# A change to a kernel

A Trainium2 kernel in raw Bass. Each change is traced through the code before it is run; then its result is given, and at the end why.

## The inputs

From the reference program:

~~~python
D_MODEL = 1024
BATCH = 1
SEQ = 256
DEPTH = 1
CTX_LEN = 256
GRID_W = 64
HEAD_DIM = 64
GQA_HEADS = 8
GQA_KV_HEADS = 2
GQA_GROUP = GQA_HEADS // GQA_KV_HEADS
DIFF_HEADS = 4
DIFF_V_DIM = 2 * HEAD_DIM
MIX_WIDTH = GQA_HEADS * HEAD_DIM + DIFF_HEADS * DIFF_V_DIM
A_Q_COLS = GQA_HEADS * HEAD_DIM
A_KV_COLS = GQA_KV_HEADS * HEAD_DIM
B_QK_COLS = DIFF_HEADS * 2 * HEAD_DIM
B_V_COLS = DIFF_HEADS * DIFF_V_DIM
QKV_COLS = A_Q_COLS + 2 * A_KV_COLS + 2 * B_QK_COLS + B_V_COLS
Q_BLOCK = 128
ROPE_THETA = 10000.0
N_EXPERTS = 32
TOP_K = 4
D_FF = D_MODEL
SWIGLU_ALPHA = 1.702
SWIGLU_LIMIT = 7.0
EXPERT_BLOCK = 128
N_MOD = 6
EPS = 1e-6
DEPTH_2 = 2
N_MIXERS = 2
N_RET = (DEPTH_2 + 1) // 2
N_S5 = DEPTH_2 // 2
RET_HEADS = 4
RET_DK = D_MODEL // RET_HEADS
RET_DV = 2 * RET_DK
RET_QK = RET_HEADS * RET_DK
RET_V = RET_HEADS * RET_DV
RET_PROJ = 2 * RET_QK + 2 * RET_V
RET_CHUNK = 128
ROPE_BASE = 10000.0
S5_GROUP = 16
S5_GROUPS = D_MODEL // S5_GROUP
S5_STATE = 64
def setup_inputs(seed=0):
    out = dict(first_inputs(seed))
    for name, value in second_inputs(seed + 1).items():
        if name != "x":
            out[name + "_2"] = value
    return out
def setup_inputs(seed=0):
    import zlib
    import numpy as np
    out = dict(_drawn_inputs(seed))
    spreads = {}
    factors = {'g_attn': 3.538,
     'gqa_q_norm': 8.0,
     'gqa_k_norm': 8.0,
     'b_router': 3.978,
     'b_in': 8.0,
     'b_out': 8.0,
     's5_lam_re_2': 64.0,
     's5_log_dt_2': 16.211,
     's5_b_re_2': 25.743,
     's5_b_im_2': 24.979,
     's5_c_re_2': 23.706,
     's5_c_im_2': 28.024,
     'ffn_conv_b_2': 5.172,
     'final_norm_g_2': 7.944,
     'diff_subln': 3.825,
     's5_lam_im_2': 5.839}
    for name, (base, spread) in spreads.items():
        noise = np.random.default_rng([zlib.crc32(name.encode()), seed]).standard_normal(out[name].shape)
        drawn = base * np.exp(spread * noise) if base else spread * noise
        out[name] = __import__('jax').numpy.asarray(drawn.astype(out[name].dtype))
    for name, factor in factors.items():
        out[name] = (out[name] * factor).astype(out[name].dtype)
    return out
~~~

## The kernel

This version passes the check below. Parts that the changes do not touch are left out, as marked.

~~~python
from contextlib import ExitStack
import numpy as np
import concourse.bass as bass
from concourse import mybir
F32 = mybir.dt.float32
I32 = mybir.dt.int32
U32 = mybir.dt.uint32
ALU = mybir.AluOpType
ACT = mybir.ActivationFunctionType
AX_X = mybir.AxisListType.X
P = 128
T = 256
TT = T // P
D = 1024
KD = D // P
# ... lines 16 to 21 left out
ATT_SCALE = HD ** -0.5
LAMBDA_INIT = 0.2
E = 32
TOP_K = 4
# ... lines 26 to 38 left out
ALPHA = 1.702
# ... lines 40 to 42 left out
EARLY_ROUT = 2
FF = 2816
KF = FF // P
# ... lines 46 to 51 left out
S5_PARTS = 4
# ... lines 53 to 60 left out
RING = 6
SLAB = 4096
BANK = 512
ARENA = 17040
# ... lines 65 to 77 left out
CONST = {}
# ... lines 79 to 89 left out
def constants():
    c = np.zeros((P, N_CONST), np.float32)
    def put(name, a):
        at, width = CONST[name]
# ... lines 94 to 99 left out
    for d in range(P):
        first = d % 32 < 16
# ... lines 102 to 120 left out
    lag = t[None, None, :] - (p[:, None, None] + P * np.arange(2)[None, :, None])
# ... lines 122 to 131 left out
MOD_KEYS = ([("ada", s) for s in range(12)] + [("ada2", 0, s) for s in range(12)]
            + [("ada2", 1, s) for s in (0, 1, 2, 3, 4, 5, 10, 11, 6, 7, 8, 9)])
MOD_NUMBER = {key: n for n, key in enumerate(MOD_KEYS)}
GROUP_END = [4, 8, 12, 16, 19, 24, 26, 32, 36]
ROWS_BANK = [4, None, 7, 0, 1, 7, 5, 4, 6]
GAP_KEYS = MOD_KEYS[19:24]
# ... lines 138 to 143 stand in the diff
    return group, n - (GROUP_END[group - 1] if group else 0)
def attention_slabs():
    keys = iter(MOD_KEYS[12:19])
    steps = [[next(keys) for _ in range(n)] for n in STEP_SLABS]
    assert next(keys, None) is None
# ... lines 149 to 154 left out
def retention_steps():
# ... lines 156 to 159 left out
            steps += [("rvar", h - 1)]
        if h + 2 < RET_HEADS:
            steps += [("rs", h + 2)]
# ... lines 163 to 169 stand in the diff
        turn.update(among=banks, next=0)
    def chunk(*keys):
        for k in keys:
            assert k not in chunks
            chunks[k] = len(chunks)
            b = turn["among"][turn["next"] % len(turn["among"])]
            bank[k], use[k] = b, uses[b]
            uses[b] += 1
            turn["next"] += 1
    def slab(key, n):
# ... lines 180 to 185 stand in the diff
    chunk(("cols", 0))
    chunk(("qa", 0), ("norm", 0), ("qa", 1))
    slabs["qa"] = len(chunks)
    slab("kva", 2)
    for key in SUMMED[:2]:
        slab(key, 0)
    slab("qb", 2)
    for key in SUMMED[2:4]:
        slab(key, 0)
    slab("kb", 4)
    for key in SUMMED[4:SUMMED_1]:
# ... lines 197 to 200 left out
    rope_uses = list(uses)
# ... lines 202 to 206 left out
        for key in ATT_SLABS[t]:
# ... lines 208 to 215 left out
    for key in GAP_KEYS[:2]:
# ... lines 217 to 219 left out
    for key in GAP_KEYS[2:]:
# ... lines 221 to 225 left out
    before_loop = len(slabs)
    chunk(("norm", 3))
    for key in MOD_KEYS[24:26]:
# ... lines 229 to 236 left out
        for key in SUMMED[SUMMED_1 + 2 * s:SUMMED_1 + 2 * s + 2]:
# ... lines 238 to 240 left out
    for step in RET_STEPS:
        if step[0] not in ("rout", "sums"):
            chunk(step)
    for s in range(4):
        slab(("rout", s), 0 if s < EARLY_ROUT else 1)
    def ffn(layer):
        if layer == 0:
            slab(MOD_KEYS[32], 0)
        chunk(("norm", 5 + 2 * layer))
        if layer == 0:
# ... lines 251 to 261 stand in the diff
        slab(("s5in", s), 2)
    chunk(*(("s5y", part) for part in range(S5_PARTS)))
    y_banks = [bank[("s5y", part)] for part in range(S5_PARTS)]
    take_turns(y_banks[0], 4, 5, y_banks[1])
    for s in range(2):
        slab(("glu", s), 2)
    take_turns(y_banks[2], y_banks[3], y_banks[0], y_banks[1])
    for s in range(2, 4):
# ... lines 270 to 278 stand in the diff
MOE_0 = SLABS_1 - EARLY_SLABS
def slot_at(n):
    return (n + 1) % RING
def places():
    slot, full, freed = {}, {}, {}
    loads = [0] * RING
    for n in range(SLABS_1 + MOE_SLABS):
        loads[slot_at(n)] += 1
        if n < SLABS_1:
            slot[SLAB_KEYS[n]], full[SLAB_KEYS[n]] = slot_at(n), 16 * loads[slot_at(n)]
    for _, j in HELD_SLABS:
        loads[slot_at(MOE_0 + j)] -= 1
    queue = [(slot_at(MOE_0 + n), None) for n in range(RING)]
    held = []
    for key in SLAB_KEYS[SLABS_1:]:
        if key == ("up", 0, 2):
# ... lines 295 to 301 stand in the diff
        queue.append((at, key))
    return slot, full, freed, [at for at, _ in held]
SLOT, FULL, FREED, HELD = places()
class Steps:
    def __init__(self, eng, sem, base=0):
        self.eng, self.sem, self.base, self.n = eng, sem, base, 0
    def mark(self, ins):
        ins.then_inc(self.sem, 1)
        self.n += 1
    def link(self, ins):
        self.mark(ins)
        self.eng.wait_ge(self.sem, self.base + self.n)
def transformer_blocks_kernel(nc, small, const, xT, cT, pos, w_ada, w_qkv, w_o, w_router, w_in,
# ... lines 315 to 317 left out
    with ctx:
        def sb(name, shape, dt=F32):
            return ctx.enter_context(nc.sbuf_tensor(name, shape, dt))
        def sem(name):
            return ctx.enter_context(nc.semaphore(name))
        ring = sb("ring", [P, RING, SLAB])
# ... lines 324 to 326 left out
        sq = sb("sq", [P, KD, T])
# ... lines 328 to 331 left out
        tiny = sb("tiny", [P, 640])
# ... lines 333 to 335 left out
        arena = sb("arena", [P, ARENA])
        psum = ctx.enter_context(nc.psum_tensor("psum", [P, 8, BANK], F32))
# ... lines 338 to 340 left out
        def sml(name):
            at, width = SMALL[name]
            return smalls[:, at:at + width]
        def flat(ap):
            return ap.rearrange("p a b -> p (a b)")
# ... lines 346 to 389 left out
        bias = cut(2, 16)
# ... lines 391 to 403 left out
        gate = cut(TT, E)
        slot_of = cut(TT, E)
        gates_t = cut(T)
        order = cut(E).bitcast(I32)
# ... lines 408 to 418 left out
        at = KD * T + TT * D + KD * T + KD * P
# ... lines 420 to 424 left out
        h2 = cut(KD, T)
# ... lines 426 to 439 left out
        spare = consts[:, CONST["rope_perm"][0]:CONST["rope_perm"][0] + 1024]
# ... lines 441 to 443 left out
        val = cut(KF, T)
        after_val = cut.at
        conv = after_decay[:, 0:4 * T].rearrange("p (a b) -> p a b", b=2 * T)
        conv_t = after_decay[:, 4 * T:8 * T].rearrange("p (a b) -> p a b", b=2 * T)
# ... lines 448 to 467 left out
        held = [ring[:, at, :] for at in HELD]
# ... lines 469 to 471 left out
        at = CONST["rope_perm"][0]
        assert CONST["fold"][0] - at >= 1024
        spare = consts[:, at:at + 1024]
        c_t = [spare[:, 512 * n:512 * n + 512].rearrange("p (a b) -> p a b", b=GROUP) for n in range(2)]
        b_block = after_decay.rearrange("p (c u n) -> p c u n", c=2, n=32)
        tab_t, tab_u = spare[:, 0:BANK], spare[:, BANK:2 * BANK]
        in_frame = spare.rearrange("p (c u t) -> p c u t", c=2, t=S5_CHUNKS)
        scanned = after_decay[:, 0:1024].rearrange("p (c u t) -> p c u t", c=2, t=S5_CHUNKS)
# ... lines 480 to 485 stand in the diff
        eye32 = tiny[:, 168:168 + E]
        pow_t, pow_u = tiny[:, 540:572], tiny[:, 604:636]
        d_lag = tiny[:, 572:604]
# ... lines 489 to 505 left out
        ring_full = [sem(f"ring_full{i}") for i in range(RING)]
# ... lines 507 to 523 left out
        h_ready = sem("h_ready")
# ... lines 525 to 563 left out
        rout_ready = sem("rout_ready")
        rout_added = sem("rout_added")
        val_ready = sem("val_ready")
        conv_start = sem("conv_start")
# ... lines 568 to 573 stand in the diff
        s5_ab = sem("s5_ab")
        s5_b_turned = sem("s5_b_turned")
        s5_b_copied = sem("s5_b_copied")
        s5_b_powers = sem("s5_b_powers")
# ... lines 578 to 598 left out
        dve_step = sem("dve_step")
        act_step = sem("act_step")
        pool_step = sem("pool_step")
        class ExpertSems:
            def __init__(self):
# ... lines 604 to 616 left out
                self.act_ready = sem("expert_act_ready")
# ... lines 618 to 623 left out
        def source(key):
            kind, s = (key, 0) if isinstance(key, str) else (key[0], key[-1])
# ... lines 626 to 656 left out
        def slab(key):
            return in_ring(SLOT[key], source(key))
        def bank(key):
            return psum[:, BANK_OF[key], :]
        def half(key, m):
            return psum[:, BANK_OF[key], T * m:T * m + T]
        def two(ap):
            return ap.rearrange("p (a b) -> p a b", a=2)
        def over_tiles(ap, n):
            return ap.unsqueeze(1).to_broadcast([P, n, ap.shape[-1]])
        def read_ready(eng, key):
            eng.wait_ge(acc_ready, CHUNK[key] + 1)
        def read_done(ins, key):
# ... lines 670 to 675 stand in the diff
        def slab_left(eng, key):
            if key in SUMMED:
                eng.wait_ge(mod_summed, SUMMED.index(key) + 1)
# ... lines 679 to 682 left out
            else:
                eng.wait_ge(acc_ready, SLABS[key])
# ... lines 685 to 697 left out
        NORMS = {
# ... lines 699 to 708 left out
        H_BASE = {1: 0, 0: 8, 2: 16, 3: 24, 5: 32, 6: 40, 7: 48}
# ... lines 710 to 731 left out
        def _(sp):
# ... lines 733 to 736 left out
            def load_slot(at, src):
                out = ring[:, at, :] if len(src.shape) == 2 else in_ring(at, src)
                sp.dma_start(out, src).then_inc(ring_full[at], 16)
# ... lines 740 to 816 left out
            with sp.If(n_jobs > 0):
                with sp.Fori(0, n_jobs) as i:
                    job = sp.value_load(jobs[0:1, bass.ds(i, 1)], min_val=0, max_val=(BLOCKS - 1) * E)
                    for j in range(6):
# ... lines 821 to 823 left out
                        sp.dma_start(ring[:, slot_at(MOE_0 + j), :], src).then_inc(again_full[j], 16)
# ... lines 825 to 841 left out
        def _(pe):
            order = {"next": 0, "loop": False}
            def begin(key):
                c = CHUNK[key]
                assert c == order["next"], (key, c, order["next"])
                order["next"] += 1
                if USE[key]:
                    pe.wait_ge(acc_free[BANK_OF[key]], USE[key])
            def end(ins):
                ins.then_inc(acc_ready, 1)
            def arrived(key):
                pe.wait_ge(ring_full[SLOT[key]], FULL[key])
            def features(key, rhs, per_chunk, k_tiles=KD, m_tiles=4, first=None, within=None):
                arrived(key)
                w = slab(key)
                for m in range(m_tiles):
# ... lines 858 to 862 left out
                    width = BANK // per_chunk
                    for k in range(k_tiles):
                        if m == 0 and first:
                            first(k)
                        r = rhs(k)
                        n, at = r.shape[-1], (m % per_chunk) * width
                        ins = nc.tensor.matmul(bank(c)[:, at:at + n], w[:, k, m * P:m * P + P], r,
# ... lines 870 to 875 stand in the diff
                    begin((key, first_chunk + t))
                    for k in range(KD):
                        ins = nc.tensor.matmul(bank((key, first_chunk + t))[:, 0:width], lhs(k, t),
                                               w[:, k, at:at + width], start=(k == 0), stop=(k == KD - 1))
                    end(ins)
            def norm(i):
                begin(("norm", i))
# ... lines 883 to 890 left out
            def h_tiles(i):
                return lambda k: pe.wait_ge(h_ready, H_BASE[i] + k + 1)
            def modulation_rows(key):
                group, s = group_of(key)
                last = MOD_NUMBER[key] + 1 == GROUP_END[group]
# ... lines 896 to 939 left out
            pe.wait_ge(h_ready, 16)
# ... lines 941 to 1126 left out
            nc.tensor.matmul(b[:, 0:E], con("before"), mask[:, 0, :], start=True, stop=True)
            nc.tensor.matmul(b[:, E:2 * E], con("ones"), mask[:, 0, :], start=True, stop=False)
            nc.tensor.matmul(b[:, E:2 * E], con("before"), mask[:, 1, :], start=False, stop=True)
# ... lines 1130 to 1160 left out
            def experts(s, halves, i, full, tile, first=False, wide=False, last_pair=False):
# ... lines 1162 to 1165 left out
                def rows(j, act, k_tiles, n_slabs, banks, j0):
# ... lines 1167 to 1172 left out
                    last = j - j0 == n_slabs - 1
                    order = [(kk, p) for kk in range(k_tiles) for p in banks]
# ... lines 1175 to 1192 left out
                def up(j):
                    rows(j, x_e, UP_TILES, 4, TURNS, 0)
                def down(j):
# ... lines 1196 to 1254 left out
            def pair_full(i):
                def full(j):
# ... lines 1257 to 1259 left out
                    else:
                        held = [h for h in HELD_SLABS if h < (i, j)]
                        pe.wait_ge(ring_full[slot_at(MOE_0 + j)], 32 * i + 16 * loads_of(j, held))
# ... lines 1263 to 1271 left out
            def loop_full(i):
                return lambda j: pe.wait_ge(ring_full[slot_at(MOE_0 + j)], i * 32 + 16 * loads_of(j, HELD_SLABS))
# ... lines 1274 to 1313 left out
            for step in RET_STEPS:
                kind, h = step[0], step[1]
# ... lines 1316 to 1372 left out
            def sum_k():
                pe.wait_ge(s5_c_powers, 1)
                pe.wait_ge(s5_g_copied, 4)
                for j in range(8):
                    for c in range(2):
                        for q in range(4):
                            ins = nc.tensor.matmul(psum[32 * q:32 * q + 32, 4 + j // 4, P * (j % 4):P * (j % 4) + P],
# ... lines 1380 to 1385 stand in the diff
                    modulation_rows(MOD_KEYS[32])
                if layer:
                    copied(pe, (("glu", 1), 0))
                    keep_busy(6)
                norm(5 + 2 * layer)
                if layer:
                    keep_busy(8)
                if layer == 0:
                    turn_b()
# ... lines 1395 to 1400 stand in the diff
                        modulation_cols(8)
                    if layer == 0 and 4 <= s < 8:
# ... lines 1403 to 1409 stand in the diff
            def chunk_inputs(part):
                copied(pe, (("s5in", part // 2), part % 2))
                if part == 0:
                    pe.wait_ge(s5_u_copied, 1)
# ... lines 1414 to 1498 left out
        def _(act):
# ... lines 1500 to 1508 left out
            def norm(i, begun=0):
# ... lines 1510 to 1515 left out
                if i < 2:
                    nc.scalar.activation(sq[:], src[:], ACT.Square).then_inc(squares_ready, 1)
# ... lines 1518 to 1531 left out
            def guesses(pairs, n, signal):
                done = ln_of(signal)
                for out, src in pairs:
                    nc.scalar.activation(out, src, ACT.Ln, scale=1.0 / n, bias=con("eps")).then_inc(done, 1)
# ... lines 1536 to 1545 left out
            def scale_and_shift(i):
                _, out, row, shift = NORMS[i]
                act.wait_ge(affine_ready, AFFINE[i])
                for k in range(KD):
                    act.wait_ge(normed_ready, 4 * norm_turn(i) + k // 2 + 1)
                    nc.scalar.activation(out[:, k, :], out[:, k, :], ACT.Identity,
                                         scale=aff[:, row, k:k + 1], bias=shift[:, k:k + 1]
# ... lines 1553 to 1603 left out
            def probabilities(u):
# ... lines 1605 to 1607 left out
                nc.scalar.activation(probs[:, u % 4, :], psum[:, 4 + u % 2, :], ACT.Exp,
                                     bias=soft[:, u, 0:1], scale=ATT_SCALE, accum_out=soft[:, u, 1:2]
# ... lines 1610 to 1665 left out
            def copy_bank(s, out, src, signal):
                nc.scalar.activation(out, src, ACT.Copy).then_inc(signal, 1)
# ... lines 1668 to 1673 left out
            def experts(s, halves, i, last=False):
# ... lines 1675 to 1681 left out
                for n in range(2):
                    act.wait_ge(s.glu_ready, i * 2 + n + 1)
                    half_of = slice(4 * n, 4 * n + 4)
                    nc.scalar.activation(tanh_of(n, width), glu[:, half_of, 0:width], ACT.Tanh,
                                         scale=ALPHA / 2).then_inc(s.tanh_ready, 1)
# ... lines 1687 to 1708 left out
            nc.scalar.activation(rstd[:, 2, :], rstd[:, 2, :], ACT.Exp, scale=-0.5).then_inc(guess_ready, 1)
# ... lines 1710 to 1714 left out
            for s in range(4):
                for t in range(TT):
# ... lines 1717 to 1721 left out
                    own.link(nc.scalar.activation(v_mean[:, 8 + n:9 + n], v_mean[:, n:n + 1], ACT.Copy,
                                                  scale=-1.0 / BANK))
                    nc.scalar.activation(v_of_head, v_of_head, ACT.Identity, bias=v_mean[:, 8 + n:9 + n]
                                         ).then_inc(v_centered, 1)
                if s == 0:
                    act.wait_ge(s5_dt, 1)
                    nc.scalar.activation(s5[:, 0, :], sml("log_dt"), ACT.Exp).then_inc(s5_exp, 1)
# ... lines 1729 to 1735 left out
            for s in range(4):
                for c in range(2):
# ... lines 1738 to 1744 left out
                    nc.scalar.activation(rot[:, n % 2, :], bank(key), ACT.Tanh, scale=0.5).then_inc(ret_tanh, 1)
            nc.scalar.preload_act_table_set(LN_AND_EXP)
            act.wait_ge(ret_gate, 8)
            for step in RET_STEPS:
                kind, h = step[0], step[1]
                if kind == "sums":
                    copy_rows(7)
                elif kind == "ro":
# ... lines 1753 to 1756 left out
                    nc.scalar.activation(flat(sq[:, 2 * c:2 * c + 2, :]), bank(step), ACT.Square).then_inc(ret_sq, 1)
# ... lines 1758 to 1766 left out
            def copy_k():
                act.wait_ge(s5_zeroed, 1)
                act.wait_ge(s5_k_summed, 1)
                for q in range(4):
                    src = flat(psum[32 * q:32 * q + 32, 4:6, :]).rearrange("p (j n) -> p j n", n=P)
                    for lag in range(LAG):
# ... lines 1773 to 1781 stand in the diff
                        ins = nc.scalar.activation(flat(b_turned[:, c]), psum[:, 4 + c, :], ACT.Copy)
                    ins.then_inc(s5_b_copied, 1)
                    copy_rows(8)
                w = sml("conv_w").rearrange("p (l c k) -> p l c k", l=2, c=3)[:, layer]
                b = sml("conv_b").rearrange("p (l k) -> p l k", l=2)[:, layer]
                for s in range(11):
                    for c in range(2):
# ... lines 1789 to 1795 left out
                        if m >= 2:
                            act.wait_ge(act_ready, 11 * layer + m - 1)
                        for a in range(2):
                            k = 2 * m + a
                            ins = nc.scalar.activation(conv[:, m % 2, a * T:a * T + T], half(key, a), ACT.Identity,
                                                       scale=w[:, 2, k:k + 1], bias=b[:, k:k + 1])
                            ins.then_inc(conv_start, 1)
# ... lines 1803 to 1813 left out
            def tanh(layer, m):
                act.wait_ge(conv_ready, 11 * layer + m + 1)
                nc.scalar.activation(conv_t[:, m % 2, :], conv[:, m % 2, :], ACT.Tanh, scale=0.5
                                     ).then_inc(conv_tanh, 1)
# ... lines 1818 to 1846 left out
            for part in range(S5_PARTS):
                act.wait_ge(s5_gelu_in, part + 1)
                nc.scalar.activation(y_of(part), y_of(part), ACT.Tanh, scale=GELU_C).then_inc(s5_gelu_t, 1)
# ... lines 1850 to 1852 left out
            act.wait_ge(s5_y_even, S5_PARTS)
            act.wait_ge(s5_y_odd, S5_PARTS)
# ... lines 1855 to 1871 left out
        def _(dve):
# ... lines 1873 to 1882 left out
            def add_squares(i):
                def add(a, b):
                    return V.tensor_tensor(a, a, b, ALU.add)
# ... lines 1886 to 1893 left out
                add(sq[:, 0, :], sq[:, 1, :]).then_inc(squares_summed, 1)
            def norm(i):
                src, out, row, _ = NORMS[i]
# ... lines 1897 to 2065 left out
            keys = [("wo0", 0), ("wo0", 1), ("wo1", 0), ("wo1", 1)]
# ... lines 2067 to 2324 left out
            for n, (name, dst) in enumerate((("rq", rq), ("rk", rk))):
                for h in range(RET_HEADS):
# ... lines 2327 to 2331 left out
                    dve.wait_ge(dve_step, own.n)
# ... lines 2333 to 2335 left out
                    dve.wait_ge(dve_step, own.n)
# ... lines 2337 to 2341 left out
            V.memset(tiny[:, 639:640], 0.0).then_inc(s5_dt, 1)
# ... lines 2343 to 2380 left out
            V.memset(tiny[:, 639:640], 0.0).then_inc(s5_ab, 1)
            sum_modulation(SUMMED_1 + 4, len(SUMMED))
            for s in range(4):
                for c in range(2):
# ... lines 2385 to 2392 left out
                    V.memset(tiny[:, 499:500], 0.0).then_inc(ret_gate, 1)
            dve.wait_ge(decay_in, 16)
            for step in RET_STEPS:
                kind, h = step[0], step[1]
                key = step
                if kind == "cols":
                    modulation(h)
                    copied(dve, key)
                    dve.wait_ge(dve_step, own.n)
                    V.tensor_scalar(aff[:, 5, :], mod2[:, 1, 8:16], 1.0, None, ALU.add).then_inc(affine_ready, 1)
                elif kind == "rs":
# ... lines 2404 to 2412 left out
                    dve.wait_ge(dve_step, own.n)
# ... lines 2414 to 2442 left out
            keys = [(("rout", s), 0) for s in range(EARLY_ROUT, 4)]
            for s, key in enumerate(keys):
                if s == 1:
                    add_squares(5)
                add_to_x(key, 2 * (EARLY_ROUT + s), mod2[:, 0, 16:24])
# ... lines 2448 to 2455 stand in the diff
                    V.tensor_scalar(aff[:, 6, :], mod2[:, 1, 32:40], 1.0, None, ALU.add).then_inc(affine_ready, 1)
                w = sml("conv_w").rearrange("p (l c k) -> p l c k", l=2, c=3)[:, layer]
                for m in range(11):
                    n = m + 11
                    key = (("up", layer, n // 2), n % 2)
                    dve.wait_ge(conv_start, 22 * layer + 2 * m + 2)
                    ps = two(bank(key))
                    cv = two(conv[:, m % 2, :])
                    for lag in (1, 2):
# ... lines 2465 to 2473 left out
                        if lag == 1:
                            dve.wait_ge(dve_step, own.n)
                    dve.wait_ge(dve_step, own.n)
                    copied(dve, key)
                    V.memset(tiny[:, 499:500], 0.0).then_inc(conv_ready, 1)
# ... lines 2479 to 2484 stand in the diff
                        add_squares(6 + 2 * layer)
                    add_to_x(key, s, mod2[:, layer, 40:48], n=1)
                x_complete(keys)
            def finish(layer, m):
                dve.wait_ge(conv_tanh, 11 * layer + m + 1)
                t, cv = conv_t[:, m % 2, :], conv[:, m % 2, :]
# ... lines 2491 to 2494 left out
                V.scalar_tensor_tensor(out=v, in0=t, scalar=0.5, in1=v, op0=ALU.mult, op1=ALU.mult
                                       ).then_inc(act_ready, 1)
                dve.wait_ge(act_ready, 11 * layer + m + 1)
# ... lines 2498 to 2514 left out
            def to_frame(part):
# ... lines 2516 to 2520 left out
                dve.wait_ge(dve_step, own.n)
# ... lines 2522 to 2527 left out
                dve.wait_ge(dve_step, own.n)
# ... lines 2529 to 2540 left out
                V.scalar_tensor_tensor(out=y, in0=y, scalar=1.0, in1=bank(("s5y", part)), op0=ALU.add, op1=ALU.mult
                                       ).then_inc(s5_gelu_in, 1)
# ... lines 2543 to 2560 left out
            dve.wait_ge(s5_y_even, S5_PARTS)
            dve.wait_ge(s5_y_odd, S5_PARTS)
# ... lines 2563 to 2579 left out
            dve.wait_ge(dve_step, own.n)
# ... lines 2581 to 2584 left out
        def _(pool):
            own = Steps(pool, pool_step)
            G = nc.gpsimd
# ... lines 2588 to 2591 left out
            def load_held(n, pieces):
                i, j = HELD_SLABS[n]
                src = up_tiles(2 * i + j % 2, j)
                for kk, at, out in pieces:
                    at += 2 * D * kk
                    pool.dma_start(out, src[:, at:at + out.shape[1]]).then_inc(held_in[n], 16)
# ... lines 2598 to 2600 left out
            pool.dma_start(flat(early_w), up_tiles(0, 2)).then_inc(early_in, 16)
# ... lines 2602 to 2613 left out
            G.tensor_copy(rk[:, 0, :], rot[:, 0, 0:T].bitcast(I32)).then_inc(pos_ready, 1)
            pool.wait_ge(ret_qk, 8)
            for h in range(RET_HEADS):
# ... lines 2617 to 2619 left out
                G.tensor_tensor(ret_sums, sq[:, 0:2, :], sq[:, 2:4, :], ALU.add).then_inc(ret_sq_paired, 1)
# ... lines 2621 to 2648 left out
            for n in range(2):
# ... lines 2650 to 2658 left out
                G.memset(tiny[:, 638:639], 0.0).then_inc(s5_b_powers, 1)
# ... lines 2660 to 2664 left out
            for lag in range(LAG):
# ... lines 2666 to 2668 left out
                if lag == 0:
                    pool.wait_ge(s5_g_turned, 4)
                    G.memset(s5_k[:], 0.0).then_inc(s5_zeroed, 1)
# ... lines 2672 to 2704 left out
            G.memset(tab_t[:, 0:1], 0.0).then_inc(s5_table, 1)
            pool.wait_ge(s5_table, 1)
            pool.wait_ge(act_ready, 11)
            in_blocks(b_block, b_turned, 0)
            pool.wait_ge(pool_step, own.n)
            G.memset(tiny[:, 638:639], 0.0).then_inc(s5_c_powers, 1)
# ... lines 2711 to 2717 left out
            G.memset(tiny[:, 638:639], 0.0).then_inc(s5_decay, 1)
# ... lines 2719 to 2725 left out
            G.memset(tiny[:, 638:639], 0.0).then_inc(s5_k_ready, 1)
            for part in range(S5_PARTS):
                pool.wait_ge(s5_gelu, part + 1)
                for lag in (1, 3):
                    for q in range(4):
                        ins = G.tensor_copy(
# ... lines 2732 to 2737 stand in the diff
    a = {k: np.asarray(v) for k, v in inputs.items()}
    def columns(v):
        return v.reshape(-1, P).T
# ... lines 2741 to 2793 left out
~~~

## The check

Each version is built for the chip and then run in the instruction-level simulator with its race detector on. The run must end, and the outputs must be finite and agree with the reference within bounds. A version can fail by a data race, a semaphore race, a deadlock, NaN or inf, wrong values, a read of memory that it has not written, or a refusal by the build. The simulator fills memory that was never written with NaN and refuses most reads of bytes that still belong to an earlier tile.

## Change 1, to the kernel above

~~~diff
--- before.py
+++ after.py
@@ -138,6 +138,14 @@
 SUMMED = MOD_KEYS[4:12] + MOD_KEYS[26:32]
 SUMMED_1 = 8
 FIRST_ROWS = 4
+PRODUCTS = {1: ("A11", "B11"), 2: ("A12", "B21"), 3: ("S4", "B22"), 4: ("A22", "T4"), 5: ("S1", "T1"),
+            6: ("S2", "T2"), 7: ("S3", "T3")}
+SEVEN = (1, 6, 7, 5, 2, 4, 3)
+SEVEN_FIRST = (1, 5, 6, 7, 2, 4, 3)
+SUM_NUMBER = {"S3": 1, "S1": 2, "S2": 3, "S4": 4}
+SEVEN_UP = (1,)
+SEVEN_DOWN = ()
+GATE_PAIRS = {layer: [0] + [m for s in range(6, 11) for m in (2 * s - 10, 2 * s - 11)] for layer in SEVEN_UP}
 def group_of(key):
     n = MOD_NUMBER[key]
     group = next(g for g, end in enumerate(GROUP_END) if n < end)
@@ -163,7 +171,7 @@
     return steps + [("cols", 7), ("rout", 0), ("rvar", RET_HEADS - 1), ("rout", 1)]
 RET_STEPS = retention_steps()
 def plan():
-    chunks, slabs, bank, use = {}, {}, {}, {}
+    chunks, slabs, bank, use, units = {}, {}, {}, {}, {}
     uses = [0] * 6
     turn = {"among": (0, 1, 2, 3), "next": 0}
     def take_turns(*banks):
@@ -180,6 +188,11 @@
         for i in range(n):
             chunk((key, i))
         slabs[key] = len(chunks)
+    def seven(keys, order=SEVEN):
+        units[keys[0]] = len(units), order
+        chunk(*((keys[0], p) for p in order))
+        for key in keys:
+            slabs[key] = len(chunks)
     chunk(("norm", 1))
     for key in MOD_KEYS[:4]:
         slab(key, 0)
@@ -251,11 +264,18 @@
             for key in MOD_KEYS[33:]:
                 slab(key, 0)
         for s in range(11):
-            slab(("up", layer, s), 2)
+            if layer in SEVEN_UP:
+                seven([("up", layer, s)], SEVEN if s else SEVEN_FIRST)
+            else:
+                slab(("up", layer, s), 2)
             if layer == 0 and s == 0:
                 chunk(("cols", 8))
-        for s in range(8):
-            slab(("down", layer, s), 1)
+        for s in range(0, 8, 2):
+            if layer in SEVEN_DOWN:
+                seven([("down", layer, s), ("down", layer, s + 1)])
+            else:
+                slab(("down", layer, s), 1)
+                slab(("down", layer, s + 1), 1)
     ffn(0)
     chunk(("norm", 6))
     for s in range(2):
@@ -270,9 +290,10 @@
         slab(("glu", s), 2)
     ffn(1)
     chunk(("norm", 8))
-    return chunks, bank, use, slabs, rope_uses, before_loop
-CHUNK, BANK_OF, USE, SLABS, ROPE_USES, SLABS_1 = plan()
+    return chunks, bank, use, slabs, rope_uses, before_loop, units
+CHUNK, BANK_OF, USE, SLABS, ROPE_USES, SLABS_1, UNITS = plan()
 SLAB_KEYS = list(SLABS)
+UNIT_KEYS = list(UNITS)
 EARLY_SLABS = 1
 MOE_SLABS = 12 * PAIRS - EARLY_SLABS
 HELD_SLABS = ((1, 3), (2, 3), (2, 7))
@@ -295,7 +316,7 @@
             for n in range(4):
                 held.append((queue.pop(0)[0], SLABS[("s5in", 1)] + (2 if n < 2 else 4)))
         if key == ("glu", 2):
-            queue = held + queue
+            queue = held[:2] + queue
         at, freed[key] = queue.pop(0)
         loads[at] += 1
         slot[key], full[key] = at, 16 * loads[at]
@@ -480,6 +501,42 @@
         states = [state_0, state_1]
         decay_t = flat(sq[:]).rearrange("p (u t) -> p u t", t=S5_CHUNKS)
         d_eye = spare.rearrange("p (u n) -> p u n", n=32)
+        sum_room = flat(ring[:, HELD[2]:HELD[2] + 2, :])
+        up_set = 3 * D
+        down_set = 2 * KF // 2 * P
+        up_sums = [arena[:, after_val + KF // 2 * 4 * P:][:, 0:up_set], sum_room[:, 0:up_set]]
+        down_sums = [sum_room[:, SLAB:SLAB + down_set], sum_room[:, 0:down_set]]
+        gates_at = [sum_room[:, n:n + D].rearrange("p (m t) -> p m t", t=T) for n in (up_set, SLAB + down_set)]
+        up_tokens = flat(sq[:]).rearrange("p (n k t) -> p n k t", n=4, t=P)
+        down_tokens = arena[:, after_val:after_val + KF // 2 * 4 * P].rearrange("p (n k t) -> p n k t", n=4, t=P)
+        first_product, with_sixth, with_seventh, with_fifth = (spare[:, T * n:T * n + T] for n in range(4))
+        assert after_val + KF // 2 * 4 * P + up_set <= ARENA
+        def up_weights(layer, s):
+            w = slab(("up", layer, s))
+            s3, s2, s4 = (up_sums[s % 2][:, D * n:D * n + D].rearrange("p (k m) -> p k m", m=T) for n in range(3))
+            return {"A11": w[:, 0:4, 0:T], "A12": w[:, 4:8, 0:T], "A21": w[:, 0:4, T:BANK], "A22": w[:, 4:8, T:BANK],
+                    "S1": w[:, 0:4, T:BANK], "S2": s2, "S3": s3, "S4": s4}
+        def down_weights(layer, s):
+            w = [slab(("down", layer, s + n)) for n in range(2)]
+            n = KF // 2 * P
+            s3, s2 = (down_sums[s // 2 % 2][:, n * i:n * i + n].rearrange("p (k m) -> p k m", m=P) for i in range(2))
+            return {"A11": w[0][:, 0:KF:2, :], "A12": w[0][:, 1:KF:2, :], "A21": w[1][:, 0:KF:2, :],
+                    "A22": w[1][:, 1:KF:2, :], "S1": w[1][:, 0:KF:2, :], "S2": s2, "S3": s3, "S4": s2}
+        def up_blocks():
+            b = {f"B{j + 1}{l + 1}": h2[:, 4 * j:4 * j + 4, P * l:P * l + P] for j in range(2) for l in range(2)}
+            return b | {f"T{n + 1}": up_tokens[:, n] for n in range(4)}
+        def down_blocks():
+            b = {f"B{j + 1}{l + 1}": val[:, j:KF:2, P * l:P * l + P] for j in range(2) for l in range(2)}
+            return b | {f"T{n + 1}": down_tokens[:, n] for n in range(4)}
+        def up_out(s, i, l):
+            m = 4 * s + 2 * i
+            out = val[:, m:m + 2, :] if m < KF else gates_at[s % 2][:, 2 * i:2 * i + 2, :]
+            return out[:, :, P * l:P * l + P]
+        def gate_pair(m):
+            s, i = (m + 11) // 2, (m + 11) % 2
+            return s, i, gates_at[s % 2][:, 2 * i:2 * i + 2, :]
+        def pairs_of(s):
+            return 0 if s < 5 else 1 if s == 5 else 2
         s5 = tiny[:, 0:14 * S5_PAIRS].rearrange("p (a b) -> p a b", b=S5_PAIRS)
         eye = tiny[:, 604:636]
         unit = tiny[:, 500:539]
@@ -568,6 +625,8 @@
         conv_ready = sem("conv_ready")
         conv_tanh = sem("conv_tanh")
         act_ready = sem("act_ready")
+        weights_summed = sem("weights_summed")
+        tokens_summed = sem("tokens_summed")
         s5_dt = sem("s5_dt")
         s5_exp = sem("s5_exp")
         s5_angle = sem("s5_angle")
@@ -670,6 +729,13 @@
             ins.then_inc(acc_free[BANK_OF[key]], 1)
         def copied(eng, key):
             eng.wait_ge(acc_free[BANK_OF[key]], USE[key] + 1)
+        def act_order(layer, m):
+            return 11 * layer + (GATE_PAIRS[layer].index(m) if layer in SEVEN_UP else m)
+        def product(key, p, m_tiles):
+            return psum[:, BANK_OF[(key, p)], 0:P * m_tiles]
+        def summed_tokens(kind, layer, n):
+            before = sum(4 * (at in SEVEN_UP) + 11 * (at in SEVEN_DOWN) for at in range(layer))
+            return before + n + (4 if kind == "down" else 0)
         def ln_of(guess):
             return guess_ln if guess is guess_ready else qk_ln if guess is qk_guess else ret_ln
         EARLY_KEYS = [("rout", s) for s in range(EARLY_ROUT)]
@@ -870,6 +936,34 @@
                                                start=(k == 0), stop=(k == k_tiles - 1))
                     if m % per_chunk == per_chunk - 1:
                         end(ins)
+            def seven_products(key, a, b, blocks_ready=None, together=()):
+                unit, order = UNITS[key]
+                n_k, m_tiles = a["A11"].shape[1], a["A11"].shape[2] // P
+                def starts(p):
+                    begin((key, p))
+                    if PRODUCTS[p][0] in SUM_NUMBER:
+                        pe.wait_ge(weights_summed, 4 * unit + SUM_NUMBER[PRODUCTS[p][0]])
+                def part(p, k, m, first, last):
+                    of_a, of_b = PRODUCTS[p]
+                    return nc.tensor.matmul(product(key, p, m_tiles)[:, P * m:P * m + P], a[of_a][:, k, P * m:P * m + P],
+                                            b[of_b][:, k, :], start=(k == first), stop=(k == last))
+                if together:
+                    for p in order[:4]:
+                        starts(p)
+                    for k in together:
+                        blocks_ready(k)
+                        for p in order[:4]:
+                            ins = part(p, k, 0, together[0], together[-1])
+                            if k == together[-1]:
+                                end(ins)
+                for p in order[4:] if together else order:
+                    starts(p)
+                    if blocks_ready and not together:
+                        blocks_ready(PRODUCTS[p][1])
+                    for m in range(m_tiles):
+                        for k in range(n_k):
+                            ins = part(p, k, m, 0, n_k - 1)
+                    end(ins)
             def tokens(key, lhs, n_tok, width, at=0, first_chunk=0):
                 w = slab(key)
                 for t in range(n_tok):
@@ -1380,6 +1474,14 @@
                                                    b_block[:, c, 4 * j + q, :], s5_c_pow[:, 4 * j + q, c, :],
                                                    start=(c == 0), stop=(c == 1))
                 ins.then_inc(s5_k_summed, 1)
+            def first_blocks(layer):
+                def ready(name):
+                    if name[0] == "T":
+                        n = {"T1": 1, "T3": 2, "T2": 3, "T4": 4}[name]
+                        pe.wait_ge(tokens_summed, summed_tokens("up", layer, n))
+                    else:
+                        pe.wait_ge(h_ready, H_BASE[5 + 2 * layer] + 4 * int(name[1]))
+                return ready
             def ffn(layer):
                 if layer == 0:
                     pe.wait_ge(rout_added, 1)
@@ -1395,6 +1497,11 @@
                     for key in MOD_KEYS[33:]:
                         modulation_rows(key)
                 for s in range(11):
+                    if layer in SEVEN_UP:
+                        arrived(("up", layer, s))
+                        seven_products(("up", layer, s), up_weights(layer, s), up_blocks(),
+                                       None if s else first_blocks(layer))
+                        continue
                     features(("up", layer, s), lambda k: h2[:, k, :], 2,
                              first=h_tiles(5 + 2 * layer) if s == 0 else None)
                     if layer == 0 and s == 0:
@@ -1403,7 +1510,7 @@
                         turn_g(s - 4)
                 for s in range(8):
                     features(("down", layer, s), lambda k: val[:, k, :], 1, k_tiles=KF, m_tiles=1,
-                             first=(lambda k: pe.wait_ge(act_ready, 11 * layer + k // 2 + 1)) if s == 0 else None)
+                             first=(lambda k: pe.wait_ge(act_ready, act_order(layer, k // 2) + 1)) if s == 0 else None)
             ffn(0)
             norm(6)
             sum_k()
@@ -1773,9 +1880,49 @@
                         ins = nc.scalar.activation(s5_k[32 * lag:32 * lag + 32, q:S5_PAIRS:4, 32 * lag:P],
                                                    src[:, :, 0:P - 32 * lag], ACT.Copy)
                 ins.then_inc(s5_k_copied, 1)
+            def copy_first(key, m_tiles):
+                unit, _ = UNITS[key]
+                if unit:
+                    copied(act, (UNIT_KEYS[unit - 1], 2))
+                read_ready(act, (key, 1))
+                read_done(nc.scalar.activation(first_product[:, 0:P * m_tiles], product(key, 1, m_tiles), ACT.Copy),
+                          (key, 1))
+            def conv_begin(layer, n):
+                m = GATE_PAIRS[layer][n]
+                s, i, gate = gate_pair(m)
+                w = sml("conv_w").rearrange("p (l c k) -> p l c k", l=2, c=3)[:, layer]
+                b = sml("conv_b").rearrange("p (l k) -> p l k", l=2)[:, layer]
+                for p in (5, 4) if i else (2, 3):
+                    copied(act, (("up", layer, s), p))
+                if n >= 2:
+                    act.wait_ge(act_ready, 11 * layer + n - 1)
+                for a in range(2):
+                    k = 2 * m + a
+                    nc.scalar.activation(conv[:, n % 2, a * T:a * T + T], gate[:, a, :], ACT.Identity,
+                                         scale=w[:, 2, k:k + 1], bias=b[:, k:k + 1]).then_inc(conv_start, 1)
+            def seven_up(layer):
+                done = 0
+                for s in range(11):
+                    late = range(done, done + pairs_of(s - 1))
+                    done += len(late)
+                    for n in late[:1]:
+                        if n:
+                            tanh(layer, n - 1)
+                        conv_begin(layer, n)
+                    copy_first(("up", layer, s), 2)
+                    for n in late[1:]:
+                        tanh(layer, n - 1)
+                        conv_begin(layer, n)
+                for n in range(done, 11):
+                    tanh(layer, n - 1)
+                    conv_begin(layer, n)
+                tanh(layer, 10)
             def ffn(layer):
                 norm(5 + 2 * layer, 3 * layer)
                 apply(5 + 2 * layer)
+                if layer in SEVEN_UP:
+                    seven_up(layer)
+                    return
                 if layer == 0:
                     act.wait_ge(s5_b_turned, 1)
                     for c in range(2):
@@ -2448,8 +2595,93 @@
             dve.wait_ge(dve_step, own.n)
             dve.wait_ge(rout_added, EARLY_ROUT)
             x_complete(keys)
+            def first_sums(layer):
+                b = up_blocks()
+                def sub(out, a, c):
+                    return V.tensor_tensor(b[out], b[a], b[c], ALU.subtract)
+                at = summed_tokens("up", layer, 0)
+                dve.wait_ge(h_ready, H_BASE[5 + 2 * layer] + 4)
+                sub("T1", "B12", "B11").then_inc(tokens_summed, 1)
+                dve.wait_ge(h_ready, H_BASE[5 + 2 * layer] + 8)
+                sub("T3", "B22", "B12").then_inc(tokens_summed, 1)
+                dve.wait_ge(tokens_summed, at + 1)
+                sub("T2", "B22", "T1").then_inc(tokens_summed, 1)
+                dve.wait_ge(tokens_summed, at + 3)
+                sub("T4", "B21", "T2").then_inc(tokens_summed, 1)
+            def plus_product(key, p, m_tiles, a, out):
+                read_ready(dve, (key, p))
+                a, src = a[:, 0:P * m_tiles], product(key, p, m_tiles)
+                if len(out.shape) == 3:
+                    a, src = two(a), two(src)
+                else:
+                    out = out[:, 0:P * m_tiles]
+                return V.tensor_tensor(out, src, a, ALU.add)
+            def with_sixth_product(key, m_tiles):
+                copied(dve, (key, 1))
+                read_done(plus_product(key, 6, m_tiles, first_product, with_sixth), (key, 6))
+                copied(dve, (key, 6))
+            def with_seventh_and_fifth(key, m_tiles, out):
+                read_done(plus_product(key, 7, m_tiles, with_sixth, with_seventh), (key, 7))
+                own.mark(plus_product(key, 5, m_tiles, with_sixth, with_fifth))
+                copied(dve, (key, 7))
+                read_done(plus_product(key, 5, m_tiles, with_seventh, out), (key, 5))
+                dve.wait_ge(dve_step, own.n)
+            def lagged_sums(layer, n):
+                m = GATE_PAIRS[layer][n]
+                gate = gate_pair(m)[2]
+                w = sml("conv_w").rearrange("p (l c k) -> p l c k", l=2, c=3)[:, layer]
+                dve.wait_ge(conv_start, 22 * layer + 2 * n + 2)
+                cv = two(conv[:, n % 2, :])
+                for lag in (1, 2):
+                    for a in range(2):
+                        k = 2 * m + a
+                        own.mark(V.scalar_tensor_tensor(out=cv[:, a, lag:T], in0=gate[:, a, 0:T - lag],
+                                                        scalar=w[:, 2 - lag, k:k + 1], in1=cv[:, a, lag:T],
+                                                        op0=ALU.mult, op1=ALU.add))
+                    dve.wait_ge(dve_step, own.n)
+                V.memset(tiny[:, 499:500], 0.0).then_inc(conv_ready, 1)
+            def finish_pair(layer, n):
+                m = GATE_PAIRS[layer][n]
+                dve.wait_ge(conv_tanh, 11 * layer + n + 1)
+                t, cv = conv_t[:, n % 2, :], conv[:, n % 2, :]
+                own.link(V.scalar_tensor_tensor(out=t, in0=t, scalar=1.0, in1=cv, op0=ALU.add, op1=ALU.mult))
+                for p in (2, 3, 4, 5):
+                    copied(dve, (("up", layer, m // 2), p))
+                v = flat(val[:, 2 * m:2 * m + 2, :])
+                V.scalar_tensor_tensor(out=v, in0=t, scalar=0.5, in1=v, op0=ALU.mult, op1=ALU.mult
+                                       ).then_inc(act_ready, 1)
+                dve.wait_ge(act_ready, 11 * layer + n + 1)
+            def seven_up(layer):
+                first_sums(layer)
+                done = 0
+                for s in range(11):
+                    key = ("up", layer, s)
+                    late = range(done, done + pairs_of(s - 1))
+                    done += len(late)
+                    for n in late[:1]:
+                        lagged_sums(layer, n)
+                    with_sixth_product(key, 2)
+                    for n in late[:1]:
+                        if n:
+                            finish_pair(layer, n - 1)
+                    with_seventh_and_fifth(key, 2, up_out(s, 1, 1))
+                    for n in late[1:]:
+                        lagged_sums(layer, n)
+                    read_done(plus_product(key, 2, 2, first_product, up_out(s, 0, 0)), (key, 2))
+                    read_done(plus_product(key, 4, 2, with_seventh, up_out(s, 1, 0)), (key, 4))
+                    for n in late[1:]:
+                        finish_pair(layer, n - 1)
+                    read_done(plus_product(key, 3, 2, with_fifth, up_out(s, 0, 1)), (key, 3))
+                for n in range(done, 11):
+                    lagged_sums(layer, n)
+                    finish_pair(layer, n - 1)
+                finish_pair(layer, 10)
             def ffn(layer):
                 norm(5 + 2 * layer)
+                if layer in SEVEN_UP:
+                    seven_up(layer)
+                    add_down(layer)
+                    return
                 if layer == 0:
                     modulation(8)
                     copied(dve, ("cols", 8))
@@ -2479,6 +2711,8 @@
                     if m >= 1:
                         finish(layer, m - 1)
                 finish(layer, 10)
+                add_down(layer)
+            def add_down(layer):
                 keys = [(("down", layer, s), 0) for s in range(8)]
                 for s, key in enumerate(keys):
                     if s == 6:
@@ -2732,6 +2966,27 @@
                             y5[32 * q:32 * q + 32, 2 * part:2 * part + 2, :].rearrange("p m (t a) -> p m t a", a=LAG)
                             [:, :, :, lag], y_lag[32 * lag:32 * lag + 32, lagged(part, q), :])
                 ins.then_inc(s5_y_odd, 1)
+            def weight_sums(key, a, free=None):
+                def add(out, x0, x1, op):
+                    return G.tensor_tensor(a[out], a[x0], a[x1], op)
+                n = 4 * UNITS[key][0]
+                add("S3", "A11", "A21", ALU.subtract).then_inc(weights_summed, 1)
+                pool.wait_ge(weights_summed, n + 1)
+                add("S1", "A21", "A22", ALU.add).then_inc(weights_summed, 1)
+                pool.wait_ge(weights_summed, n + 2)
+                add("S2", "S1", "A11", ALU.subtract).then_inc(weights_summed, 1)
+                pool.wait_ge(weights_summed, n + 3)
+                if free:
+                    read_ready(pool, free)
+                add("S4", "A12", "S2", ALU.subtract).then_inc(weights_summed, 1)
+            def in_place(key):
+                pool.wait_ge(ring_full[SLOT[key]], FULL[key])
+            read_ready(pool, ("s5y", S5_PARTS - 1))
+            for s in range(11):
+                in_place(("up", 1, s))
+                if s >= 2:
+                    read_ready(pool, (("up", 1, s - 2), 3))
+                weight_sums(("up", 1, s), up_weights(1, s))
 def kernel(**inputs):
     import concourse.bacc as bacc
     from concourse.bass_utils import run_bass_kernel_spmd
~~~

### Trace

1. Hunks in order.
- Product, order, sum-number and `GATE_PAIRS` tables. Only layer 1 up is in `SEVEN_UP`; `SEVEN_DOWN` is empty.
- `plan` gains `units` and `seven`: seven chunks per layer 1 up slab.
- At `("glu", 2)` the slot queue becomes `held[:2] + queue`.
- Views: `sum_room` (ring), `up_sums`, `gates_at`, `up_tokens` (sq), four 256-wide pieces of `spare`.
- Semaphores `weights_summed`, `tokens_summed`; helpers `act_order`, `product`, `summed_tokens`.
- PE: `seven_products`, `first_blocks`, the branch in `ffn`, and the reordered down wait.
- ACT: `copy_first`, `conv_begin`, `seven_up`.
- DVE: `first_sums`, product sums, `lagged_sums`, `finish_pair`, `seven_up`; `add_down` split out.
- Pool: `weight_sums` for 11 slabs.

2. Algebra. S1=A21+A22, S2=S1-A11, S3=A11-A21, S4=A12-S2. T1=B12-B11, T2=B22-T1, T3=B22-B12, T4=B21-T2. In Winograd's form C11=P1+P2, C22=P1+P6+P7+P5, C12=P1+P6+P5+P3, and C21=P1+P6+P7+P4, the plus sign fitting T4=B21-T2. The code writes `up_out(s,0,0)` from first_product+2, `(1,1)` from with_seventh+5, `(1,0)` from with_seventh+4, `(0,1)` from with_fifth+3. All four match. "A12" is `w[:, 4:8, 0:T]`, which is contraction half 2 and output half 1, as required.

3. S1 shares bytes with A21. S3 reads A21 first, and `pool.wait_ge(weights_summed, n + 1)` precedes the S1 write. S2 and S4 wait at n+2 and n+3. The PE never reads raw A21. PE waits for unit 0 are S1 2, S2 3, S3 1, S4 4; unit 10 has base 40. The next unit's S3 follows S4 unwaited on Pool. Could cores mix them? Each core keeps its own partitions, S3 goes to the other `up_sums` half, and reuse two units on waits for product 3. Closed.

4. Tokens. `H_BASE[7]`=48: T1 waits 52 (tiles 0-3 of h2), T3 waits 56. T2 waits tokens 1, T4 waits 3. The PE looks up T1:1, T3:2, T2:3, T4:4, matching the issue order; `before` is 0 for layer 1. Later units skip the waits, since unit 0 passed them all in the PE's order. The T tiles take 4*4*128=2048 words, exactly sq. The norm's use of sq precedes h_ready; the next squares follow down products, which come after every up product on the PE.

5. PSUM. Each product writes 256 columns of one bank, and the second m group starts after the first has ended, so clearing the bits harms nothing (the Trainium skill, PSUM page). Bank turns: 1,5,6,7 may fill four banks. ACT frees 1, DVE frees 6, then 7, then 5. With order 1,5,6,7,2,4,3, product 4 needs the bank of 5, freed before DVE asks for 2. For the order 1,6,7,5 it is also free. No cycle. Both reads of product 5 come before or with its release.

6. Scratch in `spare`. ACT copies product 1 after `copied(act, (previous, 2))`, where product 2's add is the last reader of first_product. DVE waits `copied(dve, (key, 1))`, then `(key, 6)` before using with_sixth, `(key, 7)` before with_seventh, and dve_step before with_fifth. The S5 uses of spare end before norm 7, hence before h2 exists. Each read-after-write is waited for.

7. Gates. m=0 is unit 5 half 1; unit 6 gives m=2 then 1; unit 10 gives 10 then 9. `gate_pair(2)`: 13//2=6, 13%2=1. `up_out(5,1)` has m=22, so gate index 0. Sum offsets in `sum_room`: 0:3072, gates 3072:4096 and 6912:7936, disjoint and under 8192. Unit 7 overwrites the gates of unit 5, whose reads by ACT and DVE occur in unit 6 behind conv_start.

8. Pipeline cycles. Unit 6: n=0. Unit 7: ACT tanh 0, begin 1, copy, tanh 1, begin 2; DVE lagged 1, sixth, finish 0, seventh/fifth, lagged 2, products 2 and 4, finish 1, product 3. Begin 2 waits act_ready 12, which finish 0 gives before lagged 2 is needed. Begin 3 waits 13, from finish 1 in unit 7. In the last unit n=7,8 are begun, and the tail begins 9,10: begin 10 needs finish 8, placed before lagged 10. No deadlock.

9. Down reads val[k] after `act_order(1, k//2) + 1`; m=1 is index 2, wait 14, and `finish_pair(1,2)` raises 14. `finish_pair` waits on all four products of unit m//2. Correct.

10. Ring slots. Is `HELD[2]+1` really HELD[3]? The printed queue is cyclic; counting 24 modulation, 5 qkv and 2 wo slabs (some of those lines left out) puts MOE_0 at 30, start slot 1. About 30 pops precede `("up", 0, 2)`, so HELD would be 1,2,3,4 and the room slots 3,4. Two held slots are no longer returned, so no DMA enters them. They were formerly freed at `SLABS[("s5in", 1)] + 4`, the last s5y chunk; Pool waits on exactly that chunk. Slab reload stays behind product 3, which stands behind S4, so Pool's ring_full waits and reads are ordered.

11. The arena half of `up_sums` starts at after_val+5632 and is 3072 long, bounded by the assert. Pool may write it once s5y is done, during GLU. Which tiles lie there is left out, so a live GLU operand there cannot be excluded, though nothing printed shows one.

12. Pool uses only SBUF operands; PSUM is read only by ACT and DVE. Each DVE add has one PSUM input. The operand shapes [P,2,128] agree.

13. The riskiest new access is Pool's early write to `up_sums`; the line that closes it for the ring half is `read_ready(pool, ("s5y", S5_PARTS - 1))`. For the arena half only hidden layout remains. No printed line leads to a failure, so a pass is the forecast, with a data race as the residual risk.

Verdict before the run: it passes the check (chance of passing: 73 in 100).

### Result

The version passed the check. It also gave the right result on a Trainium2 chip.

## Why change 1 passed

A near version failed with a data race:

~~~text
RaceCondition: Single-core race (core 0)
WRITE(arena) without proper synchronization with prior op READ(arena) which is PE instruction #5242, but this WRITE is only synchronized with PE instructions through #5227.
Prior Instruction I-5621 :  PE Matmult wait:S[act_ready]>=19 out=[dt.float32@psum_set+1024:[[4096, 128], [1, 256]]] in=[dt.float32@arena_set+5632:[[17040, 128], [1, 256]], dt.float32@ring_set+9984:[[24576, 128], [1, 128]]] start_tensor_calc=False stop_tensor_calc=False tile_size=(128, 128) tile_position=(0, 0) 
[cut]
~~~

From that version to this one:

~~~diff
--- before.py
+++ after.py
@@ -730,4 +730,6 @@
         def copied(eng, key):
             eng.wait_ge(acc_free[BANK_OF[key]], USE[key] + 1)
+        def act_order(layer, m):
+            return 11 * layer + (GATE_PAIRS[layer].index(m) if layer in SEVEN_UP else m)
         def product(key, p, m_tiles):
             return psum[:, BANK_OF[(key, p)], 0:P * m_tiles]
@@ -1509,5 +1511,5 @@
                 for s in range(8):
                     features(("down", layer, s), lambda k: val[:, k, :], 1, k_tiles=KF, m_tiles=1,
-                             first=(lambda k: pe.wait_ge(act_ready, 11 * layer + k // 2 + 1)) if s == 0 else None)
+                             first=(lambda k: pe.wait_ge(act_ready, act_order(layer, k // 2) + 1)) if s == 0 else None)
             ffn(0)
             norm(6)
~~~

The easiest place to break is the order in which layer 1's `val` pairs are finished. `GATE_PAIRS[1]` is 0, 2, 1, 4, 3, 6, 5, 8, 7, 10, 9. `finish_pair(1, n)` therefore writes pair `GATE_PAIRS[1][n]` in place and raises `act_ready` to 11+n+1. The down product must wait by the pair's place in that list, which `act_order` supplies: pair 7 has index 8, so the wait is 20.

The near version waited for `11 * layer + k // 2 + 1`. For pair 7 that gives 19, one short, and the message prints exactly `wait:S[act_ready]>=19`. Its ring offset 9984 is 8192+1792, and 1792 is 14·128, so k=14 and the pair is 7. The value 19 only says that n=7, pair 8, is finished. The racing write is likely the in-place `v` of `finish_pair(1, 8)`. That call stands in the tail, after the last up unit's adds, so the PE can already be in its down products.

All odd pairs waited one short. Pairs 1, 3 and 5 are finished inside the up units, at n=2, 4 and 6. The rule, that a count stands for a place in the finishing order, comes from the code; the message confirms it. The near version on a chip: not run.

The trace in hindsight. The forecast was right. Step 9 decided it: pair 1 is index 2, the wait is 14, and `finish_pair(1,2)` raises 14, all correct on recount. It tested that one pair. The near version's message falls on pair 7, where the same rule gives 20. Step 13 ranked Pool's `up_sums` write as riskiest, while the near version broke at the wait of step 9. Step 10's "MOE_0 at 30" and "About 30 pops", step 6's end of the S5 uses of `spare`, and step 11's arena tenants rested on left-out lines or a guess. The passing run reports no race or wrong value from any of these in the simulator, and the right result on the chip shows no harm there.

To carry over. When a change reorders the finishing of items counted by one semaphore, recompute each consumer's wait from the item's place in the new order, and test the items finished in the tail, after the last producer unit.
